# A change to a kernel

A Trainium2 kernel in raw Bass. Each change is traced through the code before it is run; then its result is given, and at the end why.

## The inputs

From the reference program:

~~~python
D_MODEL = 2048
BATCH = 1
SEQ = 256
DEPTH = 2
N_DIFF_HEADS = 8
DIFF_HEAD_DIM = 64
DIFF_V_DIM = 2 * DIFF_HEAD_DIM
ATTN_WIDTH = N_DIFF_HEADS * DIFF_V_DIM
CONV_WIDTH = D_MODEL - ATTN_WIDTH
CONV_K = 3
IN_PROJ_WIDTH = 3 * ATTN_WIDTH + 3 * CONV_WIDTH
D_FF = -(-8 * D_MODEL // (3 * 256)) * 256
ROPE_THETA = 10000.0
EPS = 1e-6
Q_BLOCK = 128
kernel_name = 'hybrid_diffattn_shortconv_encoder'
_drawn_inputs = setup_inputs
def setup_inputs(seed: int = 0) -> dict:
    key = jax.random.key(seed)
    ks = jax.random.split(key, 15)
    f32 = jnp.float32
    nrm = lambda k, shape, s: jax.random.normal(k, shape, f32) * s
    return {
        'x': nrm(ks[0], (BATCH, SEQ, D_MODEL), 1.0),
        'norm_mix': 1.0 + nrm(ks[1], (DEPTH, D_MODEL), 0.02),
        'w_in': nrm(ks[2], (DEPTH, D_MODEL, IN_PROJ_WIDTH), D_MODEL ** -0.5),
        'lambda_q1': nrm(ks[3], (DEPTH, DIFF_HEAD_DIM), 0.1),
        'lambda_k1': nrm(ks[4], (DEPTH, DIFF_HEAD_DIM), 0.1),
        'lambda_q2': nrm(ks[5], (DEPTH, DIFF_HEAD_DIM), 0.1),
        'lambda_k2': nrm(ks[6], (DEPTH, DIFF_HEAD_DIM), 0.1),
        'subln': 1.0 + nrm(ks[7], (DEPTH, DIFF_V_DIM), 0.02),
        'conv_w': nrm(ks[8], (DEPTH, CONV_K, CONV_WIDTH), CONV_K ** -0.5),
        'w_out': nrm(ks[9], (DEPTH, D_MODEL, D_MODEL), D_MODEL ** -0.5),
        'norm_ffn': 1.0 + nrm(ks[10], (DEPTH, D_MODEL), 0.02),
        'w_gate': nrm(ks[11], (DEPTH, D_MODEL, D_FF), D_MODEL ** -0.5),
        'w_up': nrm(ks[12], (DEPTH, D_MODEL, D_FF), D_MODEL ** -0.5),
        'w_down': nrm(ks[13], (DEPTH, D_FF, D_MODEL), D_FF ** -0.5),
        'norm_final': 1.0 + nrm(ks[14], (D_MODEL,), 0.02),
    }
def setup_inputs(seed=0):
    import zlib
    import numpy as np
    out = dict(_drawn_inputs(seed))
    spreads = {}
    factors = {'subln': 4.078, 'norm_ffn': 3.237, 'norm_final': 2.782}
    for name, (base, spread) in spreads.items():
        noise = np.random.default_rng([zlib.crc32(name.encode()), seed]).standard_normal(out[name].shape)
        drawn = base * np.exp(spread * noise) if base else spread * noise
        out[name] = __import__('jax').numpy.asarray(drawn.astype(out[name].dtype))
    for name, factor in factors.items():
        out[name] = (out[name] * factor).astype(out[name].dtype)
    return out
~~~

## The kernel

This version passes the check below. Parts that the changes do not touch are left out, as marked.

~~~python
import math
import numpy as np
from concourse import mybir
import concourse.bass as bass
F32 = mybir.dt.float32
F32R = mybir.dt.float32r
BF16 = mybir.dt.bfloat16
ALU = mybir.AluOpType
ACT = mybir.ActivationFunctionType
AX_X = mybir.AxisListType.X
P = 128
S = 256
QT = S // P
DM = 2048
DEPTH = 2
HEADS = 8
HD = 64
# ... lines 18 to 20 left out
EPS = 1e-6
THETA = 10000.0
KT = DM // P
FT = FF // P
CT = CW // P
COLS = 512
BT = COLS // P
NCH = DM // COLS
UNIT_KT = 2
LOAD_KT = 2 * UNIT_KT
NRAW = 4
NSPLIT = 4
# ... lines 33 to 38 stand in the diff
NGU = 2 * FF // COLS
NORMS = 2 * DEPTH + 1
# ... lines 41 to 46 left out
class Block:
    def __init__(self, plan, layer, name, i, by_tokens, units):
        self.layer, self.name, self.i = layer, name, i
        self.by_tokens, self.units = by_tokens, units
        self.tiles = QT if by_tokens else BT
        self.unit0, self.tile0, self.low0 = plan.units, plan.tiles, plan.lows
# ... lines 53 to 57 left out
    def slot(self, k):
        return (self.unit0 + k) % NSPLIT
    def raw(self, k):
        return (self.unit0 + k) // 2 % NRAW, (self.unit0 + k) % 2
    def landed(self, k):
# ... lines 63 to 65 left out
class Plan:
    def __init__(self):
        self.units = self.tiles = self.lows = self.taken = 0
        self.blocks = []
        self.by = {}
        for layer in range(DEPTH):
            for name, n, by_tokens, units in (("qk", NQK, False, UNITS), ("v", NV, True, UNITS),
                                              ("gate", 3 * NG, False, UNITS), ("out", NCH, True, UNITS),
                                              ("gu", NGU, True, UNITS), ("down", NCH, True, DUNITS)):
                for i in range(n):
                    b = Block(self, layer, name, i, by_tokens, units)
                    self.by[layer, name, i] = b
                    self.blocks.append(b)
    def owner(self, unit):
# ... lines 80 to 86 stand in the diff
    end = nc.sbuf_top
    place = [start]
    def at(name, shape, dtype, offset):
        return nc.alloc_sbuf_tensor_at(name, shape, dtype, offset=offset)
    def put(name, shape, dtype):
        offset = place[0]
        size = 2 if dtype == BF16 else 4
        place[0] = offset + -(-int(np.prod(shape[1:])) * size // 32) * 32
        assert place[0] <= end, (name, place[0], end)
        return at(name, shape, dtype, offset)
    raw = put("raw", [P, NRAW, LOAD_KT, COLS], F32)
    whi = put("whi", [P, NSPLIT, UNIT_KT, COLS], F32R)
    wlo = put("wlo", [P, NSPLIT, UNIT_KT, COLS], F32R)
    resid = put("resid", [P, QT, DM], F32)
    xg_at = place[0]
    xg = put("xg", [P, KT, 2 * S], F32R)
# ... lines 103 to 105 left out
    ev = put("ev", [P, BT, S], F32)
    rms_bc = put("rms_bc", [P, S], F32)
    unused_squares = put("unused_squares", [P, COLS], BF16)
# ... lines 109 to 116 stand in the diff
    neg_lam = put("neg_lam", [P, DEPTH], F32)
    sub_gain = put("sub_gain", [P, DEPTH], F32)
    neg_max = put("neg_max", [P, 2 * QT], F32)
    exp_sum = put("exp_sum", [P, 2 * QT], F32)
    exp_inv = put("exp_inv", [P, 2 * QT], F32)
    o_sq = put("o_sq", [P, QT], F32)
    o_ms = put("o_ms", [P, QT], F32)
    o_rms = put("o_rms", [P, QT], F32)
    spot = [shared]
    def share(name, shape, dtype):
        offset = spot[0]
        spot[0] = offset + int(np.prod(shape[1:])) * 4
# ... lines 129 to 139 stand in the diff
    q_hi = share("q_hi", [P, S], F32R)
    k_hi = share("k_hi", [P, S], F32R)
# ... lines 142 to 146 left out
    q_scaled = at("q_scaled", [P, S], F32, swapped_at + 8 * S)
    lam_at = swapped_at - 4 * KT * 2 * S
    lambdas = at("lambdas", [P, DEPTH, 2, 2, HD], F32, lam_at)
    lam_prod = at("lam_prod", [P, DEPTH * 2, HD], F32, lam_at + 4 * DEPTH * 4 * HD)
# ... lines 151 to 156 stand in the diff
    TURN = bank[6]
    MIX = bank[7]
    XT = [bank[4 + i] for i in range(BT)]
# ... lines 160 to 166 stand in the diff
    tables_landed = sem("tables_landed")
    swap_landed = sem("swap_landed")
    gain_landed = sem("gain_landed")
    stored = sem("stored")
    stored_2 = sem("stored_2")
    tile_done = sem("tile_done")
    unit_taken = sem("unit_taken")
    x_turned = sem("x_turned")
    rms_spread = sem("rms_spread")
    scores_done = sem("scores_done")
    turned = sem("turned")
# ... lines 178 to 183 stand in the diff
    lam_exped = sem("lam_exped")
    silu_done = sem("silu_done")
# ... lines 186 to 190 left out
    wt_copied = sem("wt_copied")
    o_squared = sem("o_squared")
# ... lines 193 to 198 stand in the diff
    lam_step = sem("lam_step")
    xg_ready = sem("xg_ready")
# ... lines 201 to 204 left out
    rope_step = sem("rope_step")
    rope_done = sem("rope_done")
# ... lines 207 to 220 left out
    o_ms_ready = sem("o_ms_ready")
    o_rms_ready = sem("o_rms_ready")
    gated = sem("gated")
    lo_bits = lambda ap: ap.bitcast(F32)
    def over_tiles(ap):
        return ap.unsqueeze(1).to_broadcast([P, BT, S])
    def cols_of(c):
        return slice(COLS * c, COLS * (c + 1))
# ... lines 229 to 232 left out
    w_in_v = w_in.rearrange("l (t p) n -> p l t n", p=P)
    w_out_v = w_out.rearrange("l (t p) n -> p l t n", p=P)
    w_gate_v = w_gate.rearrange("l (t p) n -> p l t n", p=P)
    w_up_v = w_up.rearrange("l (t p) n -> p l t n", p=P)
    w_down_v = w_down.rearrange("l (t p) n -> p l t n", p=P)
    with nc.Block() as block:
# ... lines 239 to 247 stand in the diff
                if number >= NRAW and half == 0:
                    sp.wait_ge(weights_ready, 2 * (number - NRAW) + 2)
                layer = blk.layer
                if blk.name == "gu":
                    src, t = (w_gate_v, w_up_v)[half], UNIT_KT * (k - half)
                    sp.dma_start(raw[:, slot, :, half * S:(half + 1) * S],
                                 src[:, layer, t:t + LOAD_KT, blk.i * S:(blk.i + 1) * S]
                                 ).then_inc(raw_landed[slot][half], 16)
                    return
                src, first = {"qk": (w_in_v, 0), "v": (w_in_v, NQK), "gate": (w_in_v, NQK + NV),
                              "out": (w_out_v, 0), "down": (w_down_v, 0)}[blk.name]
                t = UNIT_KT * k
# ... lines 260 to 270 stand in the diff
                sp.dma_start(out[0, P * q:P * (q + 1), 0:DM // 2], resid[:, q, 0:DM // 2]).then_inc(stored, 16)
            sp.wait_ge(stored, 16 * QT)
        @block.gpsimd
        def _(pool):
            def rms(norm):
                pool.wait_ge(ms_ready, norm + 1)
                pool.tensor_tensor(rms_tok[:], mean_sq[:], neg_half[:], ALU.pow).then_inc(rms_ready, 1)
# ... lines 278 to 287 stand in the diff
                q, k = qk[:, h, :], qk[:, h + HEADS, :]
                n = layer * HEADS + h
                scale = q_scale[:].to_broadcast([P, S])
                pool.tensor_tensor(q_scaled[:], q, scale, ALU.mult).then_inc(stage_step, 1)
                pool.tensor_tensor(q_hi[:], q, scale, ALU.mult).then_inc(stage_step, 1)
                pool.tensor_copy(k_hi[:], k).then_inc(stage_step, 1)
                pool.wait_ge(stage_step, 3 * n + 3)
                pool.tensor_tensor(q_lo[:], q_scaled[:], lo_bits(q_hi[:]), ALU.subtract)
# ... lines 296 to 310 stand in the diff
                else:
                    rms(0)
                for c in range(NQK):
                    swap(layer, c)
                pool.wait_ge(rope_done, layer * NQK + NQK)
# ... lines 316 to 335 left out
        def _(act):
            def split(blk, first, last):
                for k in range(first, last):
                    unit = blk.unit0 + k
                    slot, half = blk.raw(k)
                    if blk.name != "gu":
                        act.wait_ge(raw_landed[slot][half], blk.landed(k))
                    elif half == 0:
                        act.wait_ge(raw_landed[slot][0], blk.landed(k))
                        act.wait_ge(raw_landed[slot][1], blk.landed(k))
                    if unit >= NSPLIT:
                        prior, i = plan.owner(unit - NSPLIT)
                        if i == prior.units - 1:
                            act.wait_ge(tile_done, prior.tile0 + prior.tiles)
                        else:
                            act.wait_ge(unit_taken, prior.taken0 + i + 1)
                    act.activation(whi[:, blk.slot(k)], raw[:, slot, half * UNIT_KT:(half + 1) * UNIT_KT, :],
                                   ACT.Copy).then_inc(hi_ready, 1)
            def low_halves(blk, ev_free=None):
                if ev_free is not None:
                    act.wait_ge(ev_free[0], ev_free[1])
                for j in range(BT):
                    act.wait_ge(tile_done, blk.tile0 + j + 1)
                    act.activation(ev[:, j, :], bank[blk.bank(j)][:, S:2 * S], ACT.Copy).then_inc(low_copied, 1)
# ... lines 360 to 367 stand in the diff
                    if before > 0:
                        act.wait_ge(squared, before)
# ... lines 370 to 386 stand in the diff
                    tap = layer * (3 * CT) + (C_CONV + CT + BT * u + j)
                    act.wait_ge(z_ready, layer * CT + (BT * u + j + 1))
                    act.activation(ev[:, j, :], gates[:, CT + BT * u + j, :], ACT.Copy, scale=consts[:, tap:tap + 1]
                                   ).then_inc(conv_mid, 1)
            def conv_out(layer, u, first=0, last=BT):
                for j in range(first, last):
                    act.wait_ge(gated, layer * CT + (BT * u + j + 1))
                    act.activation(mixed[:, HEADS + BT * u + j, 0:S], ev[:, j, :], ACT.Copy).then_inc(conv_hi, 1)
# ... lines 395 to 405 left out
            def hidden_out(layer, g):
                for i in range(2):
                    t = 2 * g + i
                    act.wait_ge(hidden_turned, layer * FT + t + 1)
                    act.activation(hidden[:, t, 0:S], XT[t % BT][:, 0:S], ACT.Copy).then_inc(hidden_hi, 1)
            def exps(layer, h):
                act.wait_ge(max_ready, (layer * HEADS + h) * 2 + 2)
                for m in range(2):
                    for q in range(QT):
                        c = m * QT + q
                        last = act.activation(probs[:, m, q, :], SCORE[m][:, S * q:S * (q + 1)], ACT.Exp,
                                              bias=neg_max[:, c:c + 1], accum_out=exp_sum[:, c:c + 1])
                last.then_inc(probs_done, 1)
            def copy_weights(layer, h):
                act.wait_ge(turned, layer * HEADS + (h + 1))
                act.activation(wt[:].rearrange("p k q -> p (k q)"), TURN[:], ACT.Copy).then_inc(wt_copied, 1)
            def head_squares(layer, h):
                act.wait_ge(heads_mixed, layer * HEADS + (h + 1))
                for q in range(QT):
# ... lines 425 to 430 stand in the diff
                               ).then_inc(o_hi, 1)
# ... lines 432 to 450 stand in the diff
                    split(blk, 2, 4)
                    normed(mix, NCH - 1)
                    split(blk, 4, UNITS)
                if layer > 0:
                    act.wait_ge(tile_done, at_block[layer, "qk", 0].tile0)
                act.dma_start(cos_r[:], tables_d[0]).then_inc(tables_landed, 16)
                act.dma_start(sin_r[:], tables_d[1]).then_inc(tables_landed, 16)
                for c in range(1, NQK):
# ... lines 459 to 465 stand in the diff
                blk = at_block[layer, "v", 0]
                split(blk, 0, 2)
                low_halves(at_block[layer, "qk", NQK - 1])
# ... lines 469 to 476 left out
                for b in range(3 * NG):
# ... lines 478 to 488 left out
                    if b == 3 * NG - 1:
                        conv(layer, 0)
# ... lines 491 to 501 stand in the diff
                low_halves(at_block[layer, "gate", 3 * NG - 1], (conv_ready, layer * CT + BT))
                split(blk, 2, 4)
# ... lines 504 to 532 left out
                for d in range(1, NCH):
                    blk = at_block[layer, "down", d]
                    split(blk, 0, 2)
                    if layer == DEPTH - 1 and d == 1:
                        act.wait_ge(tile_done, at_block[layer, "down", 0].tile0)
                        act.dma_start(final_gain[:], gain_d).then_inc(gain_landed, 16)
# ... lines 539 to 544 left out
            for q in range(QT):
                act.wait_ge(rms_ready, 2 * DEPTH + q + 1)
                act.wait_ge(gained, QT * (NCH - 1) + q + 1)
# ... lines 548 to 550 left out
                act.dma_start(out[0, P * q:P * (q + 1), DM // 2:DM], resid[:, q, DM // 2:DM]).then_inc(stored_2, 16)
            act.wait_ge(stored_2, 16 * QT)
        @block.vector
        def _(dve):
            def split(blk, first, last):
                for k in range(first, last):
                    slot, half = blk.raw(k)
                    dve.wait_ge(hi_ready, blk.unit0 + k + 1)
                    dve.tensor_tensor(wlo[:, blk.slot(k)], raw[:, slot, half * UNIT_KT:(half + 1) * UNIT_KT, :],
                                      lo_bits(whi[:, blk.slot(k)]), ALU.subtract).then_inc(weights_ready, 1)
            def sums(blk, qk_block=None):
                for j in range(BT):
                    dst = ev[:, j, :] if qk_block is None else qk[:, qk_block * BT + j, :]
                    dve.wait_ge(low_copied, blk.low0 + j + 1)
                    dve.tensor_tensor(dst, bank[blk.bank(j)][:, 0:S], ev[:, j, :], ALU.add).then_inc(bank_free, 1)
            def rotate(layer, c):
                n = layer * NQK + c
# ... lines 568 to 589 stand in the diff
                    g = gain_column(norm, t)
                    dve.wait_ge(xg_hi, norm * KT + t + 1)
                    dve.scalar_tensor_tensor(xg[:, t, S:2 * S], XT[i][:, 0:S], consts[:, g:g + 1],
                                             lo_bits(xg[:, t, 0:S]), ALU.mult, ALU.subtract).then_inc(xg_ready, 1)
            def norm_sums(norm):
                dve.wait_ge(squared, (norm + 1) * QT * NCH)
                dve.reduce_sum(mean_sq[:], sq_sum[:], AX_X).then_inc(ms_step, 1)
                dve.wait_ge(ms_step, norm + 1)
                dve.tensor_scalar(mean_sq[:], mean_sq[:], 1.0 / DM, EPS, ALU.mult, ALU.add).then_inc(ms_ready, 1)
# ... lines 599 to 601 left out
            def scale_tables(layer):
                dve.wait_ge(tables_landed, layer * 32 + 32)
                dve.wait_ge(rms_copied, layer + 1)
                dve.tensor_tensor(cos_r[:], cos_r[:], rms_bc[:], ALU.mult).then_inc(tables_ready, 1)
                dve.tensor_tensor(sin_r[:], sin_r[:], rms_bc[:], ALU.mult).then_inc(tables_ready, 1)
                dve.tensor_tensor(rms2_bc[:], rms_bc[:], rms_bc[:], ALU.mult).then_inc(tables_ready, 1)
            def v_out(layer, i):
                blk = at_block[layer, "v", i]
                dve.wait_ge(rms_ready, 2 * layer + 1)
                for q in range(QT):
                    dve.wait_ge(tile_done, blk.tile0 + q + 1)
                    dve.tensor_scalar(v_tok[:, q, cols_of(i)], bank[blk.bank(q)][:], rms_tok[:, q:q + 1], None,
                                      ALU.mult).then_inc(bank_free, 1)
            def gate_out(layer, g, scale):
                blk = at_block[layer, "gate", g]
                for j in range(BT):
                    dve.wait_ge(bank_free, blk.tile0 + j + 1)
                    dve.tensor_tensor(gates[:, g * BT + j, :], ev[:, j, :], scale[:], ALU.mult).then_inc(gate_stored, 1)
# ... lines 620 to 638 left out
            def conv_low(layer, u, first=0, last=BT):
                for j in range(first, last):
                    t = HEADS + BT * u + j
                    dve.wait_ge(conv_hi, layer * CT + (BT * u + j + 1))
                    dve.tensor_tensor(mixed[:, t, S:2 * S], ev[:, j, :], lo_bits(mixed[:, t, 0:S]), ALU.subtract
                                      ).then_inc(conv_ready, 1)
# ... lines 645 to 680 left out
            def hidden_products(layer, g):
# ... lines 682 to 684 left out
                for q in range(QT):
                    dve.wait_ge(silu_done, (layer * NGU + g) * QT + q + 1)
                    dve.scalar_tensor_tensor(ev[:, QT + q, :], bank[blk.bank(q)][:, S:2 * S], rms_tok[:, q:q + 1],
                                             ev[:, q, :], ALU.mult, ALU.mult).then_inc(bank_free, 1)
            def hidden_low(layer, g):
                for i in range(2):
                    t = 2 * g + i
                    dve.wait_ge(hidden_hi, layer * FT + t + 1)
                    dve.tensor_tensor(hidden[:, t, S:2 * S], XT[t % BT][:, 0:S], lo_bits(hidden[:, t, 0:S]),
                                      ALU.subtract).then_inc(hidden_ready, 1)
            def lam_products():
                dve.wait_ge(lam_landed, 16)
                dve.tensor_tensor(lam_prod[:].rearrange("p (l m) d -> p l m d", l=DEPTH), lambdas[:, :, :, 0, :],
                                  lambdas[:, :, :, 1, :], ALU.mult).then_inc(lam_step, 1)
                dve.wait_ge(lam_step, 1)
                dve.reduce_sum(lam_sum[:], lam_prod[:], AX_X).then_inc(lam_step, 1)
            def lam_values():
                for l in range(DEPTH):
                    lam_init = 0.8 - 0.6 * math.exp(-0.3 * l)
                    dve.tensor_scalar(sub_gain[:, l:l + 1], consts[:, C_SUB + l:C_SUB + l + 1], 1.0 - lam_init, None,
                                      ALU.mult).then_inc(set_up, 1)
                dve.wait_ge(lam_exped, 1)
                for l in range(DEPTH):
                    dve.tensor_tensor(lam_dif[:, l:l + 1], lam_exp[:, 2 * l + 1:2 * l + 2],
                                      lam_exp[:, 2 * l:2 * l + 1], ALU.subtract).then_inc(lam_step, 1)
                for l in range(DEPTH):
                    lam_init = 0.8 - 0.6 * math.exp(-0.3 * l)
                    dve.wait_ge(lam_step, 3 + l)
                    dve.tensor_scalar(neg_lam[:, l:l + 1], lam_dif[:, l:l + 1], lam_init, None, ALU.subtract
                                      ).then_inc(set_up, 1)
            def final_gains(c):
                dve.wait_ge(gain_landed, 16)
                for q in range(QT):
                    at_c = resid[:, q, cols_of(c)]
                    dve.wait_ge(squared, 2 * DEPTH * QT * NCH + QT * c + q + 1)
                    dve.tensor_tensor(at_c, at_c, final_gain[:, cols_of(c)], ALU.mult).then_inc(gained, 1)
# ... lines 721 to 733 stand in the diff
                    split(blk, 0, 2)
                    add_residual(at_block[layer - 1, "down", NCH - 1])
# ... lines 736 to 741 left out
                    split(blk, 7, UNITS)
                    scale_tables(layer)
# ... lines 744 to 758 stand in the diff
                    if layer == 0 and c == 3:
                        lam_values()
# ... lines 761 to 767 stand in the diff
                split(blk, 0, 2)
                v_out(layer, 0)
# ... lines 770 to 796 left out
                conv_neighbours(layer, 0)
                split(blk, 4, 6)
# ... lines 799 to 808 stand in the diff
                split(blk, 2, 3)
# ... lines 810 to 854 left out
            for q in range(QT):
# ... lines 856 to 858 left out
                dve.wait_ge(squared, 2 * DEPTH * QT * NCH + QT * (NCH - 1) + q + 1)
# ... lines 860 to 869 left out
        def _(pe):
            def unit_there(blk, k):
                pe.wait_ge(weights_ready, blk.unit0 + k + 1)
# ... lines 873 to 881 stand in the diff
                    w = {j: slice(P * j, P * (j + 1)) for j in js}
# ... lines 883 to 889 stand in the diff
                                pe.matmul(b[j][:], whi[:, blk.slot(k), i, w[j]], moving[:, kt, :], start=(kt == 0),
                                          stop=False, skip_group_check=True)
                            for j in js:
                                done = pe.matmul(b[j][:, 0:S], wlo[:, blk.slot(k), i, w[j]], moving[:, kt, 0:S],
# ... lines 894 to 900 stand in the diff
                    unit_there(blk, k)
                for q in range(QT):
# ... lines 903 to 905 left out
                    for k in ks:
                        for i in range(UNIT_KT):
# ... lines 908 to 915 left out
                            done = pe.matmul(b[:], x_lo, w_hi, start=False, stop=final)
                        if final:
                            done.then_inc(tile_done, 1)
                        elif q == QT - 1:
                            done.then_inc(unit_taken, 1)
# ... lines 921 to 933 stand in the diff
                    t = BT * c + i
                    if c > 0:
                        pe.wait_ge(xg_ready, norm * KT + t - BT + 1)
                    for q in range(QT):
                        done = pe.transpose(XT[i][:, P * q:P * (q + 1)], resid[:, q, P * t:P * (t + 1)], ident[:])
                    done.then_inc(x_turned, 1)
            def spread_rms(layer):
                pe.wait_ge(rms_ready, 2 * layer + 1)
                pe.wait_ge(xg_ready, (2 * layer + 1) * KT)
                for q in range(QT):
                    done = pe.matmul(RMS[:, P * q:P * (q + 1)], rms_tok[:, q:q + 1].to_broadcast([P, P]), ident[:],
                                     start=True, stop=True)
                done.then_inc(rms_spread, 1)
            def scores(layer, h):
# ... lines 948 to 952 left out
                for q in range(QT):
                    for i, (q_part, k_part) in enumerate(parts):
                        for m in range(2):
                            rows = slice(HD * m, HD * (m + 1))
                            done = pe.matmul(SCORE[m][:, S * q:S * (q + 1)], q_part[rows, P * q:P * (q + 1)],
                                             k_part[rows, :], start=(i == 0), stop=(i == len(parts) - 1))
                done.then_inc(scores_done, 1)
            def turn_weights(layer, h):
                n = layer * HEADS + h
                pe.wait_ge(w_step, 6 * n + 6)
                for k in range(QT):
                    for q in range(QT):
                        done = pe.transpose(TURN[:, S * k + P * q:S * k + P * (q + 1)],
                                            probs[:, 0, q, P * k:P * (k + 1)], ident[:])
                done.then_inc(turned, 1)
            def mix(layer, h):
# ... lines 969 to 974 left out
                for q in range(QT):
                    for k in range(QT):
                        done = pe.matmul(MIX[:, P * q:P * (q + 1)], wt[:, k, P * q:P * (q + 1)],
                                         v_tok[:, k, h * P:(h + 1) * P], start=(k == 0), stop=(k == QT - 1))
                done.then_inc(heads_mixed, 1)
            def turn_head(layer, h):
                pe.wait_ge(o_scaled, (layer * HEADS + h + 1) * QT)
                for q in range(QT):
                    done = pe.transpose(MIX[:, S + P * q:S + P * (q + 1)], o_tok[:, q, :], ident[:])
                done.then_inc(heads_turned, 1)
            def turn_hidden(layer, g):
# ... lines 986 to 988 left out
                for i in range(2):
                    for q in range(QT):
                        done = pe.transpose(XT[(2 * g + i) % BT][:, P * q:P * (q + 1)],
                                            ev[:, QT + q, P * i:P * (i + 1)], ident[:])
                    done.then_inc(hidden_turned, 1)
# ... lines 994 to 1013 stand in the diff
                    products(blk, [0, 1], xg)
                    turn_x(mix_norm, NCH - 1)
                    for k in range(2, UNITS - 2):
# ... lines 1017 to 1019 left out
                    normed_there(mix_norm, UNITS - 1)
                    products(blk, [UNITS - 2, UNITS - 1], xg)
# ... lines 1022 to 1028 stand in the diff
                    products(blk, [UNITS - 2, UNITS - 1], xg)
                blk = at_block[layer, "v", 0]
                for k in range(UNITS):
# ... lines 1032 to 1096 left out
                for d in range(NCH):
                    blk = at_block[layer, "down", d]
                    final = layer == DEPTH - 1 and d == NCH - 1
                    for k in range(DUNITS - FINAL_UNITS if final else DUNITS):
                        if d == 0:
                            pe.wait_ge(hidden_ready, layer * FT + UNIT_KT * (k + 1))
# ... lines 1103 to 1111 left out
def kernel(x, norm_mix, w_in, lambda_q1, lambda_k1, lambda_q2, lambda_k2, subln, conv_w, w_out, norm_ffn,
           w_gate, w_up, w_down, norm_final):
    import concourse.bacc as bacc
    from concourse.bass_utils import run_bass_kernel_spmd
    arr = np.ascontiguousarray
# ... lines 1117 to 1122 stand in the diff
    lam = arr(np.broadcast_to(lam[None], (P,) + lam.shape))
    gain = arr(np.broadcast_to(np.asarray(norm_final)[None], (P, DM)))
    half = HD // 2
    inv = np.float32(THETA) ** (-np.arange(0, HD, 2, dtype=np.float32) / np.float32(HD))
    ang = np.arange(S, dtype=np.float32)[None, :] * inv[np.arange(P) % half][:, None]
# ... lines 1128 to 1134 stand in the diff
            for n, a in ins.items()]
    out = nc.dram_tensor("out_dram", (1, S, DM), F32, kind="ExternalOutput").ap()
    build_program(nc, *args, out)
    r = run_bass_kernel_spmd(nc, [{f"{n}_dram": a for n, a in ins.items()}], core_ids=[0])
    return r.results[0]["out_dram"]
~~~

## The check

Each version is built for the chip and then run in the instruction-level simulator with its race detector on. The run must end, and the outputs must be finite and agree with the reference within bounds. A version can fail by a data race, a semaphore race, a deadlock, NaN or inf, wrong values, a read of memory that it has not written, or a refusal by the build. The simulator fills memory that was never written with NaN and refuses most reads of bytes that still belong to an earlier tile.

## Change 1, to the kernel above

~~~diff
--- before.py
+++ after.py
@@ -33,6 +33,7 @@
 FINAL_UNITS = NSPLIT - 1
 UNITS = KT // UNIT_KT
 DUNITS = FT // UNIT_KT
+FIRST_UNITS = 4
 NQK = 2 * AW // COLS
 NV = AW // COLS
 NG = CW // COLS
@@ -80,7 +81,7 @@
         for b in self.blocks:
             if unit < b.unit0 + b.units:
                 return b, unit - b.unit0
-def build_program(nc, x, w_in, w_out, w_gate, w_up, w_down, consts_d, lambdas_d, tables_d, ident_d, gain_d, out):
+def build_program(nc, x, x_t_d, w_in, w_out, w_gate, w_up, w_down, consts_d, lambdas_d, tables_d, ident_d, gain_d, out):
     plan = Plan()
     at_block = plan.by
     start = -(-nc.sbuf_base // 32) * 32
@@ -109,8 +110,8 @@
     consts = put("consts", [P, N_CONST], F32)
     ident = put("ident", [P, P], F32)
     neg_half = put("neg_half", [P, QT], F32)
-    eps = put("eps", [P, QT], F32)
     q_scale = put("q_scale", [P, 1], F32)
+    table_loaded = put("table_loaded", [P, 1], F32)
     sq_sum = put("sq_sum", [P, QT, NCH], F32)
     mean_sq = put("mean_sq", [P, QT], F32)
     rms_tok = put("rms_tok", [P, QT], F32)
@@ -129,11 +130,14 @@
         assert spot[0] <= shared_end, name
         return at(name, shape, dtype, offset)
     qk = share("qk", [P, 2 * HEADS, S], F32)
+    gates_at = spot[0]
     gates = share("gates", [P, 2 * CT, S], F32)
     v_tok = share("v_tok", [P, QT, AW], F32)
     mixed = share("mixed", [P, KT, 2 * S], F32R)
     swapped_at = spot[0]
     swapped = share("swapped", [P, BT, S], F32)
+    swapped_2 = at("swapped_2", [P, BT, S], F32, gates_at)
+    swaps = [swapped, swapped_2]
     cos_r = share("cos_r", [P, S], F32)
     sin_r = share("sin_r", [P, S], F32)
     rms2_bc = share("rms2_bc", [P, S], F32)
@@ -151,6 +155,7 @@
     lam_sum = at("lam_sum", [P, DEPTH * 2], F32, lam_at + 4 * DEPTH * 6 * HD)
     lam_exp = at("lam_exp", [P, DEPTH * 2], F32, lam_at + 4 * DEPTH * 6 * HD + 32)
     lam_dif = at("lam_dif", [P, DEPTH], F32, lam_at + 4 * DEPTH * 6 * HD + 64)
+    x_t = at("x_t", [P, KT, S], F32, gates_at)
     final_gain = at("final_gain", [P, DM], F32, xg_at)
     bank = [nc.alloc_psum_tensor(f"bank{i}", [P, COLS], F32) for i in range(8)]
     SCORE = [bank[4], bank[5]]
@@ -160,7 +165,9 @@
     RMS = bank[6]
     sem = nc.alloc_semaphore
     raw_landed = [[sem(f"raw_landed{i}_{half}") for half in range(2)] for i in range(NRAW)]
-    x_landed = [sem(f"x_landed{k}") for k in range(UNITS)]
+    first_half_landed = [sem(f"first_half_landed{k}") for k in range(FIRST_UNITS)]
+    x_t_landed = [sem(f"x_t_landed{k}") for k in range(UNITS)]
+    x_landed = [sem(f"x_landed{q}") for q in range(QT)]
     ident_landed = sem("ident_landed")
     consts_landed = sem("consts_landed")
     lam_landed = sem("lam_landed")
@@ -178,6 +185,7 @@
     heads_mixed = sem("heads_mixed")
     heads_turned = sem("heads_turned")
     hi_ready = sem("hi_ready")
+    first_half_hi = sem("first_half_hi")
     low_copied = sem("low_copied")
     xg_hi = sem("xg_hi")
     squared = sem("squared")
@@ -193,6 +201,7 @@
     o_hi = sem("o_hi")
     out_ready_2 = sem("out_ready_2")
     weights_ready = sem("weights_ready")
+    first_half_ready = sem("first_half_ready")
     bank_free = sem("bank_free")
     set_up = sem("set_up")
     warm_set = sem("warm_set")
@@ -239,9 +248,14 @@
         @block.sync
         def _(sp):
             x_v = x.rearrange("o (q p) n -> p (o q) n", p=P)
-            def load_x(k):
-                at_k = slice(UNIT_KT * P * k, UNIT_KT * P * (k + 1))
-                sp.dma_start(resid[:, :, at_k], x_v[:, :, at_k]).then_inc(x_landed[k], 16)
+            def load_x_t(k):
+                tiles = slice(UNIT_KT * k, UNIT_KT * (k + 1))
+                sp.dma_start(x_t[:, tiles, :], x_t_d[:, tiles, :]).then_inc(x_t_landed[k], 16)
+            def load_by_tile(k):
+                slot, half = k // 2, k % 2
+                for i, landed in ((0, first_half_landed[k]), (1, raw_landed[slot][half])):
+                    sp.dma_start(raw[:, slot, UNIT_KT * half + i, :], w_in_v[:, 0, UNIT_KT * k + i, cols_of(0)]
+                                 ).then_inc(landed, 16)
             def load(blk, k):
                 number, half = (blk.unit0 + k) // 2, k % 2
                 slot = number % NRAW
@@ -260,11 +274,22 @@
                 t = OUT_ORDER[t] if blk.name == "out" else t
                 sp.dma_start(raw[:, slot, UNIT_KT * half:UNIT_KT * (half + 1), :],
                              src[:, layer, t:t + UNIT_KT, cols_of(first + blk.i)]).then_inc(raw_landed[slot][half], 16)
+            first, second = plan.blocks[:2]
+            for k in range(FIRST_UNITS):
+                load_x_t(k)
+                load_by_tile(k)
+            for k in range(FIRST_UNITS, UNITS):
+                load_x_t(k)
+                load(first, k)
+            for k in range(UNITS // 2):
+                load(second, k)
             sp.dma_start(ident[:], ident_d).then_inc(ident_landed, 16)
-            for blk in plan.blocks:
+            for q in range(QT):
+                sp.dma_start(resid[:, q, :], x_v[:, q, :]).then_inc(x_landed[q], 16)
+            for k in range(UNITS // 2, UNITS):
+                load(second, k)
+            for blk in plan.blocks[2:]:
                 for k in range(blk.units):
-                    if blk.unit0 == 0:
-                        load_x(k)
                     load(blk, k)
             for q in range(QT):
                 sp.wait_ge(out_ready, q + 1)
@@ -278,10 +303,10 @@
             def swap(layer, c):
                 blk = at_block[layer, "qk", c]
                 pool.wait_ge(bank_free, blk.tile0 + BT)
-                if layer * NQK + c > 0:
-                    pool.wait_ge(rope_done, layer * NQK + c)
+                if layer * NQK + c > 1:
+                    pool.wait_ge(rope_done, layer * NQK + c - 1)
                 for r in range(4):
-                    pool.dma_start(swapped[32 * r:32 * r + 32],
+                    pool.dma_start(swaps[c % 2][32 * r:32 * r + 32],
                                    qk[32 * (r ^ 1):32 * (r ^ 1) + 32, c * BT:(c + 1) * BT, :]
                                    ).then_inc(swap_landed, 16)
             def stage(layer, h):
@@ -296,15 +321,13 @@
                 pool.tensor_tensor(k_lo[:], k, lo_bits(k_hi[:]), ALU.subtract).then_inc(staged, 1)
             def head_rms(layer, h):
                 n = layer * HEADS + h
-                pool.wait_ge(o_squared, n + 1)
-                pool.tensor_tensor(o_ms[:], o_sq[:], eps[:], ALU.add).then_inc(o_ms_ready, 1)
                 pool.wait_ge(o_ms_ready, n + 1)
                 pool.tensor_tensor(o_rms[:], o_ms[:], neg_half[:], ALU.pow).then_inc(o_rms_ready, 1)
             def gate(layer, u):
                 for j in range(BT):
                     pool.wait_ge(conv_step, layer * (2 * CT) + (2 * BT * u + BT + j + 1))
                     pool.tensor_tensor(ev[:, j, :], ev[:, j, :], gates[:, BT * u + j, :], ALU.mult).then_inc(gated, 1)
-            pool.wait_ge(set_up, 3)
+            pool.wait_ge(set_up, 2)
             for layer in range(DEPTH):
                 if layer > 0:
                     rms(2 * layer)
@@ -360,8 +383,7 @@
             def squares(norm, c):
                 for q in range(QT):
                     if norm == 0:
-                        act.wait_ge(x_landed[2 * c], 16)
-                        act.wait_ge(x_landed[2 * c + 1], 16)
+                        act.wait_ge(x_landed[q], 16)
                     else:
                         act.wait_ge(bank_free, chunk_source(norm, c).tile0 + q + 1)
                     before = norm * QT * NCH + QT * c + q
@@ -370,17 +392,21 @@
                     act.activation(unused_squares[:], resid[:, q, cols_of(c)], ACT.Square,
                                    accum_out=sq_sum[:, q, c:c + 1]).then_inc(squared, 1)
             def first_normed(k):
-                for i in range(UNIT_KT):
-                    t = UNIT_KT * k + i
+                act.wait_ge(x_t_landed[k], 16)
+                for t in range(UNIT_KT * k, UNIT_KT * (k + 1)):
                     g = gain_column(0, t)
-                    act.wait_ge(x_turned, t + 1)
-                    act.activation(xg[:, t, 0:S], XT[t % BT][:, 0:S], ACT.Copy, scale=consts[:, g:g + 1]
-                                   ).then_inc(xg_hi, 1)
+                    act.activation(xg[:, t, 0:S], x_t[:, t, :], ACT.Copy, scale=consts[:, g:g + 1]).then_inc(xg_hi, 1)
+            def split_by_tile(k):
+                slot, half = k // 2, k % 2
+                act.wait_ge(first_half_landed[k], 16)
+                act.activation(whi[:, k, 0], raw[:, slot, UNIT_KT * half, :], ACT.Copy).then_inc(first_half_hi, 1)
+                act.wait_ge(raw_landed[slot][half], 16)
+                act.activation(whi[:, k, 1], raw[:, slot, UNIT_KT * half + 1, :], ACT.Copy).then_inc(hi_ready, 1)
             def normed(norm, c):
                 for i in range(BT):
                     t = BT * c + i
                     g = gain_column(norm, t)
-                    act.wait_ge(x_turned, norm * KT + t + 1)
+                    act.wait_ge(x_turned, (norm - 1) * KT + t + 1)
                     act.activation(xg[:, t, 0:S], XT[i][:, 0:S], ACT.Copy, scale=consts[:, g:g + 1]).then_inc(xg_hi, 1)
             def conv(layer, u):
                 for j in range(BT):
@@ -425,6 +451,8 @@
                     last = act.activation(o_tok[:, q, :], MIX[:, P * q:P * (q + 1)], ACT.Square,
                                           scale=(2 * HD) ** -0.5, accum_out=o_sq[:, q:q + 1])
                 last.then_inc(o_squared, 1)
+                act.wait_ge(o_squared, layer * HEADS + (h + 1))
+                act.activation(o_ms[:], o_sq[:], ACT.Copy, bias=EPS).then_inc(o_ms_ready, 1)
             def head_out(layer, h):
                 act.wait_ge(heads_turned, layer * HEADS + (h + 1))
                 act.activation(mixed[:, h, 0:S], MIX[:, S:2 * S], ACT.Copy, scale=sub_gain[:, layer:layer + 1]
@@ -432,19 +460,20 @@
             def gates_stored(layer, n):
                 return gate_stored, layer * (2 * CT) + n
             act.dma_start(consts[:], consts_d).then_inc(consts_landed, 16)
-            act.dma_start(lambdas[:], lambdas_d).then_inc(lam_landed, 16)
+            act.wait_ge(set_up, 2)
+            act.activation(table_loaded[:], q_scale[:], ACT.Copy)
             for layer in range(DEPTH):
                 mix, ffn = 2 * layer, 2 * layer + 1
                 blk = at_block[layer, "qk", 0]
                 if layer == 0:
                     act.wait_ge(consts_landed, 16)
-                    for k in range(UNITS):
+                    for k in range(FIRST_UNITS):
+                        first_normed(k)
+                        split_by_tile(k)
+                    for k in range(FIRST_UNITS, UNITS):
                         first_normed(k)
                         split(blk, k, k + 1)
-                        if k == 2:
-                            squares(0, 0)
-                        elif k in (3, 5, 7):
-                            squares(0, k // 2)
+                    act.dma_start(lambdas[:], lambdas_d).then_inc(lam_landed, 16)
                 else:
                     split(blk, 0, 2)
                     squares(mix, NCH - 1)
@@ -459,7 +488,13 @@
                     blk = at_block[layer, "qk", c]
                     split(blk, 0, 2)
                     low_halves(at_block[layer, "qk", c - 1])
-                    split(blk, 2, UNITS)
+                    if layer == 0 and c == 1:
+                        for n in range(NCH):
+                            split(blk, 2 + n, 3 + n)
+                            squares(mix, n)
+                        split(blk, 2 + NCH, UNITS)
+                    else:
+                        split(blk, 2, UNITS)
                     if layer == 0 and c == 2:
                         act.wait_ge(lam_step, 2)
                         act.activation(lam_exp[:], lam_sum[:], ACT.Exp).then_inc(lam_exped, 1)
@@ -491,11 +526,11 @@
                     split(blk, 4, 6)
                     head_squares(layer, h - 1)
                     split(blk, 6, 7)
-                    if b == 3 * NG - 1:
-                        conv_out(layer, 0)
                     exps(layer, h)
                     head_out(layer, h - 1)
                     split(blk, 7, UNITS)
+                    if b == 3 * NG - 1:
+                        conv_out(layer, 0)
                 blk = at_block[layer, "out", 0]
                 split(blk, 0, 2)
                 copy_weights(layer, HEADS - 1)
@@ -568,22 +603,30 @@
                 tiles = qk[:, c * BT:(c + 1) * BT, :]
                 dve.wait_ge(tables_ready, layer * 3 + 3)
                 dve.wait_ge(swap_landed, n * 64 + 64)
-                dve.tensor_tensor(swapped[:], swapped[:], over_tiles(sin_r[:]), ALU.mult).then_inc(rope_step, 1)
+                other = swaps[c % 2]
+                dve.tensor_tensor(other[:], other[:], over_tiles(sin_r[:]), ALU.mult).then_inc(rope_step, 1)
                 dve.tensor_tensor(tiles, tiles, over_tiles(cos_r[:]), ALU.mult).then_inc(rope_step, 1)
                 dve.wait_ge(rope_step, n * 2 + 2)
-                dve.tensor_tensor(tiles, tiles, swapped[:], ALU.add).then_inc(rope_done, 1)
+                dve.tensor_tensor(tiles, tiles, other[:], ALU.add).then_inc(rope_done, 1)
             def add_residual(blk):
                 for q in range(QT):
                     at_c = resid[:, q, cols_of(blk.i)]
                     dve.wait_ge(tile_done, blk.tile0 + q + 1)
                     dve.tensor_tensor(at_c, bank[blk.bank(q)][:], at_c, ALU.add).then_inc(bank_free, 1)
             def first_low_parts(k):
-                for i in range(UNIT_KT):
-                    t = UNIT_KT * k + i
+                for t in range(UNIT_KT * k, UNIT_KT * (k + 1)):
                     g = gain_column(0, t)
                     dve.wait_ge(xg_hi, t + 1)
-                    dve.scalar_tensor_tensor(xg[:, t, S:2 * S], XT[t % BT][:, 0:S], consts[:, g:g + 1],
+                    dve.scalar_tensor_tensor(xg[:, t, S:2 * S], x_t[:, t, :], consts[:, g:g + 1],
                                              lo_bits(xg[:, t, 0:S]), ALU.mult, ALU.subtract).then_inc(xg_ready, 1)
+            def split_by_tile(k):
+                slot, half = k // 2, k % 2
+                dve.wait_ge(first_half_hi, k + 1)
+                dve.tensor_tensor(wlo[:, k, 0], raw[:, slot, UNIT_KT * half, :], lo_bits(whi[:, k, 0]), ALU.subtract
+                                  ).then_inc(first_half_ready, 1)
+                dve.wait_ge(hi_ready, k + 1)
+                dve.tensor_tensor(wlo[:, k, 1], raw[:, slot, UNIT_KT * half + 1, :], lo_bits(whi[:, k, 1]),
+                                  ALU.subtract).then_inc(weights_ready, 1)
             def low_parts(norm, c):
                 for i in range(BT):
                     t = BT * c + i
@@ -721,13 +764,15 @@
             dve.memset(unused_squares[:], 0.0).then_inc(warm_set, 1)
             dve.memset(neg_half[:], -0.5).then_inc(set_up, 1)
             dve.memset(q_scale[:], HD ** -0.5).then_inc(set_up, 1)
-            dve.memset(eps[:], EPS).then_inc(set_up, 1)
             for layer in range(DEPTH):
                 mix, ffn = 2 * layer, 2 * layer + 1
                 blk = at_block[layer, "qk", 0]
                 if layer == 0:
                     dve.wait_ge(consts_landed, 16)
-                    for k in range(UNITS):
+                    for k in range(FIRST_UNITS):
+                        first_low_parts(k)
+                        split_by_tile(k)
+                    for k in range(FIRST_UNITS, UNITS):
                         first_low_parts(k)
                         split(blk, k, k + 1)
                 else:
@@ -744,15 +789,18 @@
                 for c in range(1, NQK):
                     blk = at_block[layer, "qk", c]
                     split(blk, 0, 2)
-                    if layer == 0 and c == 1:
+                    if layer == 0 and c == 2:
                         norm_sums(mix)
                     sums(at_block[layer, "qk", c - 1], c - 1)
                     split(blk, 2, 4)
-                    if layer == 0 and c == 1:
+                    if layer == 0 and c == 2:
                         norm_spread(layer)
                         scale_tables(layer)
                     split(blk, 4, 6)
-                    rotate(layer, c - 1)
+                    if layer > 0:
+                        rotate(layer, c - 1)
+                    elif c > 1:
+                        rotate(layer, c - 2)
                     split(blk, 6, UNITS)
                     if layer == 0 and c == 2:
                         lam_products()
@@ -761,7 +809,10 @@
                 blk = at_block[layer, "v", 0]
                 split(blk, 0, 2)
                 sums(at_block[layer, "qk", NQK - 1], NQK - 1)
-                split(blk, 2, 7)
+                split(blk, 2, 3)
+                if layer == 0:
+                    rotate(layer, NQK - 2)
+                split(blk, 3, 7)
                 rotate(layer, NQK - 1)
                 split(blk, 7, UNITS)
                 blk = at_block[layer, "v", 1]
@@ -799,10 +850,10 @@
                 head_scale(layer, HEADS - 2)
                 row_max(layer, HEADS - 1)
                 split(blk, 6, 7)
-                conv_low(layer, 0)
                 combine(layer, HEADS - 1)
                 split(blk, 7, UNITS)
                 head_low(layer, HEADS - 2)
+                conv_low(layer, 0)
                 blk = at_block[layer, "out", 0]
                 split(blk, 0, 2)
                 sums(at_block[layer, "gate", 3 * NG - 1])
@@ -873,9 +924,10 @@
             def tile_free(blk, j):
                 if blk.tile0 + j >= BT:
                     pe.wait_ge(bank_free, blk.tile0 + j + 1 - BT)
-            def products(blk, ks, moving):
-                for k in ks:
-                    unit_there(blk, k)
+            def products(blk, ks, moving, halves=range(UNIT_KT)):
+                if halves[-1] == UNIT_KT - 1:
+                    for k in ks:
+                        unit_there(blk, k)
                 for pair in range(0, BT, 2):
                     js = (pair, pair + 1)
                     b = {j: bank[blk.bank(j)] for j in js}
@@ -883,7 +935,7 @@
                     if ks[0] == 0:
                         tile_free(blk, pair + 1)
                     for k in ks:
-                        for i in range(UNIT_KT):
+                        for i in halves:
                             kt = UNIT_KT * k + i
                             final = k == blk.units - 1 and i == UNIT_KT - 1
                             for j in js:
@@ -894,7 +946,7 @@
                                                  start=False, stop=final, skip_group_check=True)
                                 if final:
                                     done.then_inc(tile_done, 1)
-                        if pair == BT - 2 and k < blk.units - 1:
+                        if pair == BT - 2 and k < blk.units - 1 and halves[-1] == UNIT_KT - 1:
                             done.then_inc(unit_taken, 1)
             def products_by_tokens(blk, ks, standing, order=range(FT)):
                 for k in ks:
@@ -921,13 +973,6 @@
             def keep_busy(times):
                 for _ in range(times):
                     pe.matmul(bank[BT - 1][:], unused_squares[:, 0:P], unused_squares[:], start=True, stop=True)
-            def first_turn(k):
-                pe.wait_ge(x_landed[k], 16)
-                for i in range(UNIT_KT):
-                    t = UNIT_KT * k + i
-                    for q in range(QT):
-                        done = pe.transpose(XT[t % BT][:, P * q:P * (q + 1)], resid[:, q, P * t:P * (t + 1)], ident[:])
-                    done.then_inc(x_turned, 1)
             def turn_x(norm, c):
                 pe.wait_ge(bank_free, chunk_source(norm, c).tile0 + QT)
                 for i in range(BT):
@@ -994,20 +1039,19 @@
             def normed_there(norm, k):
                 pe.wait_ge(xg_ready, norm * KT + UNIT_KT * (k + 1))
             pe.wait_ge(warm_set, 1)
-            keep_busy(12)
-            pe.wait_ge(ident_landed, 16)
+            keep_busy(13)
             for layer in range(DEPTH):
                 mix_norm, ffn = 2 * layer, 2 * layer + 1
                 blk = at_block[layer, "qk", 0]
                 if layer == 0:
-                    first_turn(0)
-                    keep_busy(8)
-                    first_turn(1)
-                    keep_busy(4)
-                    for k in range(UNITS - 2):
+                    for k in range(FIRST_UNITS):
+                        normed_there(0, k)
+                        pe.wait_ge(first_half_ready, k + 1)
+                        products(blk, [k], xg, halves=[0])
+                        products(blk, [k], xg, halves=[1])
+                    for k in range(FIRST_UNITS, UNITS - 2):
                         normed_there(0, k)
                         products(blk, [k], xg)
-                        first_turn(k + 2)
                     normed_there(0, UNITS - 1)
                     products(blk, [UNITS - 2, UNITS - 1], xg)
                 else:
@@ -1022,7 +1066,8 @@
                 for c in range(1, NQK):
                     blk = at_block[layer, "qk", c]
                     products(blk, [0, 1], xg)
-                    if layer == 0 and c == 1:
+                    if layer == 0 and c == 2:
+                        pe.wait_ge(ident_landed, 16)
                         spread_rms(layer)
                     for k in range(2, UNITS - 2):
                         products(blk, [k], xg)
@@ -1117,6 +1162,7 @@
     def tiled(v):
         v = np.asarray(v)
         return v.reshape(-1, P).T
+    x_t = arr(np.asarray(x)[0].T.reshape(KT, P, S).transpose(1, 0, 2))
     consts = arr(np.concatenate([tiled(norm_mix), tiled(norm_ffn), tiled(conv_w), tiled(subln)], axis=1))
     lam = np.stack([np.stack([np.asarray(lambda_q1), np.asarray(lambda_k1)], 1),
                     np.stack([np.asarray(lambda_q2), np.asarray(lambda_k2)], 1)], 1)
@@ -1128,7 +1174,7 @@
     sign = np.where(np.arange(P) % HD < half, np.float32(-1), np.float32(1))[:, None]
     tables = arr(np.stack([np.cos(ang), np.sin(ang) * sign]).astype(np.float32))
     nc = bacc.Bacc("TRN2", target_bir_lowering=False, num_devices=1)
-    ins = {"x": arr(x), "w_in": arr(w_in), "w_out": arr(w_out), "w_gate": arr(w_gate), "w_up": arr(w_up),
+    ins = {"x": arr(x), "x_t": x_t, "w_in": arr(w_in), "w_out": arr(w_out), "w_gate": arr(w_gate), "w_up": arr(w_up),
            "w_down": arr(w_down), "consts": consts, "lambdas": lam, "tables": tables,
            "ident": np.eye(P, dtype=np.float32), "gain": gain}
     args = [nc.dram_tensor(f"{n}_dram", a.shape, mybir.dt.from_np(a.dtype), kind="ExternalInput").ap()
~~~

### Trace

1. Hunks in order.
 - `FIRST_UNITS = 4`, and `build_program` takes `x_t_d`.
 - `eps` goes and `table_loaded` comes. `swapped_2` (4 KiB) and `x_t` (16 KiB) lie at `gates_at`.
 - Semaphores: `first_half_landed`, `x_t_landed`, `x_landed` per q, `first_half_hi`, `first_half_ready`.
 - SP: transposed x and by-tile weights first, then `ident` and `resid` midway through block 1.
 - Pool: `swap` alternates `swaps[c % 2]` with a looser `rope_done` wait. `head_rms` loses its add. The `set_up` wait falls to 2.
 - ACT: `squares` waits per q, `first_normed` reads `x_t`, `split_by_tile` is new, `x_turned` is rebased, `o_ms` is made on ACT, `lambdas` is loaded later, squares move into qk block 1, and `conv_out` moves later.
 - DVE: `rotate` uses `other`, low parts read `x_t`, splits go by tile, norm work moves to c == 2, layer 0 rotates lag by one more block, and `conv_low` moves.
 - PE: `products` takes `halves`, `first_turn` goes, and the `ident` wait and `spread_rms` move to c == 2.
 - Host: `x_t` is built.

2. Host layout. `x[0].T.reshape(KT, P, S).transpose(1, 0, 2)` gives [p, t, s] = x[s, 128t+p]. The old transpose of `resid` gave the same values. Units 0 to 7 load tiles 2k and 2k+1, each with its own semaphore waited at 16. This closes.

3. By-tile weights. For k=0, `first_half_landed[0]` covers raw slot 0 tile 0 and `raw_landed[0][0]` covers tile 1. For k=3 the slot is 1, half 1, tiles 2 and 3. Each `raw_landed` gets one 16 here, as with the old single DMA. ACT writes `whi[:, k, 0]`, then DVE waits `first_half_hi` k+1. Tile 1 goes through `hi_ready` k+1. k stays below NSPLIT=4, so no slot is reused. This closes.

4. PE halves. With `halves=[0]` there is no `unit_there`, but `first_half_ready >= k+1` was waited. `kt=0` has `start=True` only in that call. With `halves=[1]`, `unit_there` waits `weights_ready` k+1, and `unit_taken` is raised once. For k=4 the range's last element is 1, so the old path runs. Counts stay at one per unit.

5. SP stalls. Block 1 unit 0 has number 4 and waits `weights_ready >= 2`. Unit 2 waits for 4. Both are raised by the by-tile splits, whose data is already queued ahead. Block 1 units 4 to 7 wait for 6 and 8, after `ident` and `resid`. The `ident` and `resid` loads do not depend on PE, and the PE work behind 6 and 8 needs only data queued ahead, so no cycle forms.

6. Does `x_t` get overwritten while it is read? The first overlapping write is `swap(0, 1)` into `swapped_2`. It waits `bank_free >= 8`, raised by the block 1 sums. Those wait on `low_copied`, then `tile_done`, then PE, which waited `xg_ready` 16 after all `x_t` reads. This closes. `gates` itself is written in the gate blocks, by DVE after `rotate(layer, 3)`, whose reads precede on the same strict FIFO. The later write waits on `bank_free` counts from still later DVE sums.

7. `x_turned` now starts at norm 1, and `(norm - 1) * KT + t + 1` matches. The `xg_ready` count keeps its 16 from norm 0, so `turn_x` keeps its numbers. `ident` is waited before `spread_rms`, the first remaining use, and transposes of later norms follow it on PE.

8. Norm 0 statistics. `squares(mix, n)`, n=0..3, gives `squared` 8 during ACT's block 1. DVE's `norm_sums` at c == 2 waits for 8. Then Pool's `rms(0)` gives `rms_ready` 1 and PE spreads. ACT's block 1 does not wait on any of this, so no cycle appears in the printed lines.

9. `o_ms`. ACT waits its own `o_squared`, then writes `o_ms` with `ACT.Copy, bias=EPS`. The next head's write comes after `head_out` of the earlier head, which waits `heads_turned`, then `o_scaled`, then Pool's `o_rms`. The overwrite is ordered. `set_up` now reaches 2 plus 4. Printed waits on it ask for 2. Any other wait on `set_up` would be in omitted lines, and nothing is claimed from those.

10. Rope buffers. Is a buffer refilled too early? Swap number n reuses the buffer of n-2 and needs `rope_done >= n-1`. The code waits `layer * NQK + c - 1`, which is n-1: for n=2 it is 1, for n=4 (layer 1, c=0) it is 3. For n=0 and n=1 there is no earlier user among the swaps. The buffer reuse closes.

11. Rope completion counting. Is the landing of each swap told apart from the next? Each swap issues four DMAs with `.then_inc(swap_landed, 16)`, 64 in all, and rotate n waits `swap_landed >= n * 64 + 64`. Before the change, swap n waited `rope_done >= n`, so rotate n-1 had already waited out every earlier increment. Only one group was ever in flight. Now swap 1 waits only `bank_free >= 8`. Nothing waits on `swap_landed` between swap 0 and swap 1.

12. Trace on layer 0. Pool does `rms(0)` before the swap loop. `ms_ready` now comes from DVE at c == 2, just before `sums(..., 0, ...)`'s successor, that is `sums` of block 1. So Pool issues swap 0 after `rms_ready`, and swap 1 as soon as those four sums finish. The two groups are issued close together. DVE's first `rotate(0, 0)` comes after `split(blk, 4, 6)` and waits `swap_landed >= 64`. By then both groups, up to 128, may be feeding the semaphore. A count of 64 can be made of, say, three DMAs of swap 0 and one of swap 1, or of partial increments from both. `rotate` would then read `swapped` with one 32-partition quarter not yet landed.

13. Does queue order save it? All eight DMAs are on the Pool queue. The Trainium skill's DMA page says that two DMAs through the same engine are not ordered in completion. It also says that DMAs in flight sharing one semaphore can meet an earlier threshold with the later one's increments, and asks for one semaphore per in-flight slot. The suspicion stands. The same holds for swap 2, which waits `rope_done >= 1` and so may overlap swap 1 against the wait for 128.

14. Remaining places. `conv_out` and `conv_low` both move after unit 7's split, on ACT and DVE. `low_halves` still waits `conv_ready` before `ev` is overwritten. `lambdas` lies in `mixed`, which is unwritten so early, and `lam_products` waits `lam_landed`. `table_loaded` reads `q_scale` after `set_up` 2. These close.

15. Weighing. The only fault found is `swap_landed`: double buffering gave the data two slots but left one counter for both. The wait for 64 in the first rotate is meetable by increments of two unordered DMA groups on every schedule's ordering graph, whatever the timing. The matching unordered read of `swapped` follows from it, but the ambiguous wait is met first. The forecast is a semaphore race on `swap_landed`. The unprinted `set_up` waits are the lesser uncertainty.

Verdict before the run: it fails with a semaphore race (chance of passing: 14 in 100).

### Result

The version failed with a semaphore race.

~~~text
SemaphoreRace: DVE (I-5213) waits for semaphore $126 swap_landed >= 64, which can be met by Pool (I-1299) (incremented it to 16), Pool (I-1300) (incremented it to 32), Pool (I-1301) (incremented it to 48), Pool (I-1302) (incremented it to 64) and also by Pool (I-1304) (incremented it to 80), Pool (I-1305) (incremented it to 96), Pool (I-1306) (incremented it to 112), Pool (I-1307) (incremented it to 128): on hardware the wait may pass after either.
~~~

## Trying a fix

Steps 11 to 13 found this. I-1299 to I-1302 are swap 0, raising `swap_landed` to 64; I-1304 to I-1307 are swap 1, raising it to 128. Rotate 0's DVE wait, I-5213, counts either group. Each buffer of `swaps` needs its own counter.

~~~diff
--- before.py
+++ after.py
@@ -173,5 +173,5 @@
     lam_landed = sem("lam_landed")
     tables_landed = sem("tables_landed")
-    swap_landed = sem("swap_landed")
+    swap_landed = [sem(f"swap_landed{i}") for i in range(2)]
     gain_landed = sem("gain_landed")
     stored = sem("stored")
@@ -309,5 +309,5 @@
                     pool.dma_start(swaps[c % 2][32 * r:32 * r + 32],
                                    qk[32 * (r ^ 1):32 * (r ^ 1) + 32, c * BT:(c + 1) * BT, :]
-                                   ).then_inc(swap_landed, 16)
+                                   ).then_inc(swap_landed[c % 2], 16)
             def stage(layer, h):
                 q, k = qk[:, h, :], qk[:, h + HEADS, :]
@@ -603,5 +603,5 @@
                 tiles = qk[:, c * BT:(c + 1) * BT, :]
                 dve.wait_ge(tables_ready, layer * 3 + 3)
-                dve.wait_ge(swap_landed, n * 64 + 64)
+                dve.wait_ge(swap_landed[c % 2], n // 2 * 64 + 64)
                 other = swaps[c % 2]
                 dve.tensor_tensor(other[:], other[:], over_tiles(sin_r[:]), ALU.mult).then_inc(rope_step, 1)
~~~

`NQK` is 4, so `c % 2` equals `n % 2`, and the waits per counter are 64, 128, 192 and 256. Swap n follows `rope_done >= n - 1`, hence rotate n-2 and its wait, so only one group per counter is in flight. The cost is one more semaphore. The main risk is a fault that this one hid: a left-out wait on `set_up`, or the moved `conv_out` and `o_ms` work. The printed lines show none. Chance of passing: 85 in 100.

The patched version passed the check.

The run confirms the repair: the check passes with one counter for each buffer of `swaps`, though the patched version was not run on a chip. The patch cures the fault and adds no wait. Swap 1 may still be in flight beside swap 0, so the looser `rope_done` wait and the double buffering stay, at the cost of one more semaphore. The risks that the forecast named, `set_up`, `conv_out` and `o_ms`, did not show.

## Why change 1 failed

The deciding rule is in the Trainium skill's DMA page: DMAs in flight that share a semaphore can fill each other's counts, so each in-flight slot needs its own. Before the change, `pool.wait_ge(rope_done, layer * NQK + c)` kept one group in flight.

The result on a chip could be wrong: the DMA engines finish independently, so increments of swap 1 from engines that are ahead can fill the count while another engine still owes its share of swap 0, and `rotate` may read bytes of `swapped` that have not landed. The version was not run on a chip.

The trace in hindsight. The forecast was right, and steps 11 to 13 decided it.

Step 12's "Pool issues swap 0 after `rms_ready`" holds as program order only: Pool itself raises `rms_ready` in `rms(0)`, ahead of swap 0. The waits on the way are for `ms_ready` in `rms` and for `bank_free` in `swap`, and no printed Pool line waits for `rms_ready`. The race does not depend on it.

Step 12's "one 32-partition quarter not yet landed" and its example of three whole DMAs of swap 0 and one of swap 1 are too strong. By the same DMA page, each engine's increment lands only after that engine's earlier writes, and on the Pool queue all 16 engines post one for each DMA. Once a DMA of swap 1 has all its 16, swap 0 has landed. The partial increments that the step also names are the real danger: what can be missing is the share of the engines that are behind.

Step 12's overlap of swap 1 with swap 0 is the pair reported. Step 13's overlap of swap 2 with swap 1 against 128 follows from the code, but no message reports it. Step 9 left unprinted `set_up` waits open; the patched version keeps that change and passes, so the check finds nothing there. The trace named no second fault, and the passing run shows none.

To carry over. When a change gives DMA-filled data a second buffer and loosens the wait before the refill, check whether the landing semaphore is still shared: if nothing orders the second group's increments after the first group's wait, or after the increments that this wait counts, give each buffer its own counter and threshold, or restore the order.
